# A change to a kernel

A Trainium2 kernel in raw Bass. Each change is traced through the code before it is run; then its result is given, and at the end why.

## The inputs

From the reference program:

~~~python
D_MODEL = 1024
BATCH = 1
SEQ = 512
DEPTH = 1
HEAD_DIM = 64
FOX_HEADS = 8
NSA_HEADS = 8
NSA_KV_HEADS = 2
CMP_BLOCK = 32
CMP_STRIDE = 16
CMP_HIDDEN = 256
SLC_BLOCK = 64
SLC_TOPK = 16
WINDOW = 512
Q_BLOCK = 128
N_GROUPS = 4
EXPERTS_PER_GROUP = 4
N_EXPERTS = N_GROUPS * EXPERTS_PER_GROUP
TOP_K_IN_GROUP = 2
D_EXPERT = 512
RMS_EPS = 1e-6
NEG_INF = -1e30
FORCE_SCORE = 1e4
FOX_W = FOX_HEADS * HEAD_DIM
NSA_W = NSA_HEADS * HEAD_DIM
NSA_KV_W = NSA_KV_HEADS * HEAD_DIM
IN_COLS = (FOX_W, FOX_W, FOX_W, FOX_HEADS,
           NSA_W, NSA_KV_W, NSA_KV_W, NSA_KV_W, NSA_KV_W, NSA_KV_W, NSA_KV_W, 3 * NSA_HEADS,
           D_MODEL, D_MODEL)
D_IN = sum(IN_COLS)
A_HEADS = 8
A_HEAD_DIM = 64
A_WIDTH = A_HEADS * A_HEAD_DIM
DECAY_LORA = 64
ICLR_LORA = 64
DECAY_SCALE = 0.6065306597
GN_EPS = 64e-5
B_HEADS = 8
QK_NOPE_DIM = 64
QK_ROPE_DIM = 32
V_HEAD_DIM = 64
Q_LORA_RANK = 256
KV_LORA_RANK = 128
B_WIDTH = B_HEADS * V_HEAD_DIM
ROPE_THETA = 10000.0
NORM_EPS = 1e-6
def setup_inputs(seed=0):
    out = dict(first_inputs(seed))
    for name, value in second_inputs(seed + 1).items():
        if name != "x":
            out[name + "_2"] = value
    return out
def setup_inputs(seed=0):
    import zlib
    import numpy as np
    out = dict(_drawn_inputs(seed))
    spreads = {}
    factors = {'fox_q_g': 6.794,
     'fox_k_g': 3.632,
     'nsa_q_g': 7.496,
     'nsa_k_g': 5.155,
     'b_router': 8.0,
     'b_gate_2': 23.002,
     'k_k_2': 47.704,
     'gn_bias_2': 57.281,
     'g_q_2': 8.0,
     'g_kv_2': 6.847,
     'w0_2': 3.307,
     'w_decay_up_2': 5.807,
     'w_iclr_up_2': 2.775,
     'k_a_2': 8.0,
     'gn_gain_2': 8.0}
    for name, (base, spread) in spreads.items():
        noise = np.random.default_rng([zlib.crc32(name.encode()), seed]).standard_normal(out[name].shape)
        drawn = base * np.exp(spread * noise) if base else spread * noise
        out[name] = __import__('jax').numpy.asarray(drawn.astype(out[name].dtype))
    for name, factor in factors.items():
        out[name] = (out[name] * factor).astype(out[name].dtype)
    return out
~~~

## The kernel

This version passes the check below. Parts that the changes do not touch are left out, as marked.

~~~python
from contextlib import ExitStack
import numpy as np
import concourse.bass as bass
from concourse import mybir
F32 = mybir.dt.float32
BF16 = mybir.dt.bfloat16
U32 = mybir.dt.uint32
I32 = mybir.dt.int32
ALU = mybir.AluOpType
ACT = mybir.ActivationFunctionType
AX = mybir.AxisListType
EPS = 1e-6
# ... lines 13 to 53 left out
    def __init__(self, eng, own):
        self.eng, self.own, self.n, self.seen = eng, own, 0, {}
    def wait_ge(self, sem, n):
        if self.seen.get(sem.name, 0) < n:
            self.eng.wait_ge(sem, n)
            self.seen[sem.name] = n
    def after(self):
        if self.n:
            self.eng.wait_ge(self.own, self.n)
    def chain(self, f):
        self.after()
        self.n += 1
        return f().then_inc(self.own, 1)
# ... lines 67 to 70 left out
    def __init__(self, banks, rings, full, empty):
        self.banks, self.rings, self.sfull, self.sfree = banks, rings, full, empty
        self.at = {r: 0 for r in rings}
        self.uses = [0] * len(banks)
        self.table = {}
    def take(self, pe, ring, key):
        b = self.rings[ring][self.at[ring] % len(self.rings[ring])]
        self.at[ring] += 1
        assert key not in self.table, key
        self.uses[b] += 1
        self.table[key] = (b, self.uses[b])
        if self.uses[b] > 1:
            pe.wait_ge(self.sfree[b], self.uses[b] - 1)
        return self.banks[b]
    def ap(self, key):
        return self.banks[self.table[key][0]]
    def full(self, key):
        return self.sfull[self.table[key][0]]
    def free(self, key):
        return self.sfree[self.table[key][0]]
    def filled(self, key):
        b, u = self.table[key]
        return self.sfull[b], u
    def drained(self, key):
        b, u = self.table[key]
        return self.sfree[b], u
class Weights:
    def __init__(self, slots, sems):
        self.slots, self.sems, self.count = slots, sems, [0] * len(slots)
        self.table, self.before, self.held, self.ends, self.n = {}, {}, {}, {}, 0
# ... lines 101 to 104 left out
        self.before[name], self.held[s] = self.held.get(s), name
        v = self.slots[s][:, 0:k * cols].rearrange("p (k n) -> p k n", n=cols)
        self.table[name] = (s, v, self.count[s])
    def ap(self, name):
        return self.table[name][1]
    def sem(self, name):
        return self.sems[self.table[name][0]]
    def loaded(self, name):
        return self.sem(name), self.table[name][2]
    def last(self, name, key):
        self.ends[name] = key
    def old(self, name):
        return self.ends[self.before[name]] if self.before[name] else None
class Hand:
    def __init__(self, sem):
        self.sem, self.n = sem, 0
# ... lines 121 to 123 left out
def weave(first, second, take=1, of=1):
    a, b = True, True
    n = 0
    while a or b:
        if a:
            a = next(first, None) is not None
        n += 1
        if b and (n * take % of < take or not a):
            b = next(second, None) is not None
# ... lines 133 to 139 left out
    for _ in steps(items, *stages):
        pass
def after_steps(n, g):
    for _ in range(n):
        yield 1
    yield from g
class Place:
    def __init__(self, t, n, at=0):
        self.t, self.n, self.at = t, n, at
# ... lines 149 to 162 left out
def flat(ap):
    return ap.rearrange("p a b -> p (a b)")
def wcols(w, c0, n, rows=1024):
    return w[0:rows, c0:c0 + n].rearrange("(k p) n -> p k n", p=128)
def build(nc, a, coff, out, xs_dram, ys_dram):
    with ExitStack() as ctx:
        sem = lambda name: ctx.enter_context(nc.semaphore(name))
        pt, vt, st, gt = nc.tensor, nc.vector, nc.scalar, nc.gpsimd
        pe = Eng(nc.tensor, sem("tensor_own"))
        ve = Eng(nc.vector, sem("vector_own"))
        ac = Eng(nc.scalar, sem("scalar_own"))
        po = Eng(nc.gpsimd, sem("gpsimd_own"))
        sy = Eng(nc.sync, sem("sync_own"))
        ncst = sum(v[1] for v in coff.values())
        sb = lambda name, shape, dt=F32: ctx.enter_context(nc.sbuf_tensor(name, shape, dt))
        cst = sb("cst", [128, ncst])
        C = {k: cst[:, o:o + n] for k, (o, n) in coff.items()}
        ident = C["ident"]
# ... lines 181 to 183 left out
        X = sb("X", [128, 4, 1024])
        HT = sb("HT", [128, 8, 512])
        NW = 3
        CAP, OV = 96, 10
# ... lines 188 to 191 left out
        PT = sb("PT", [128, 96])
        BR = sb("BR", [128, 28])
        SM = sb("SM", [128, 1024])
        ARN = 29050
        AR = sb("AR", [128, ARN])
        banks = [ctx.enter_context(nc.psum_tensor(f"pb{i}", [128, 512], F32))[:, :] for i in range(8)]
        P = Psum(banks, {"S": (0, 1, 2), "T": (3, 4, 5), "O": (6, 7)},
                 [sem(f"bank{i}_full") for i in range(8)], [sem(f"bank{i}_free") for i in range(8)])
# ... lines 200 to 223 left out
        s_z = sem("zeros_written")
# ... lines 225 to 256 left out
        s_keep = sem("rows_kept")
# ... lines 258 to 265 left out
        s_feat = sem("features_ready")
        s_sig2 = sem("sigmoids2_ready")
        s_ob = sem("gated_heads_ready")
        s_za = sem("first_gates_ready")
        s_tanh = sem("decay_tanh_ready")
# ... lines 271 to 275 left out
        s_rk = sem("receptance_products_ready")
# ... lines 277 to 284 left out
        s_td = sem("inverses_stored")
# ... lines 286 to 291 stand in the diff
        s_out2 = sem("branch_rows_ready")
# ... lines 293 to 301 left out
        ALLT = range(4)
        mm = pt.matmul
        bar = {"n": 0}
        part = {}
# ... lines 306 to 310 left out
        def rstd_ve(dst, ss, n, m, y, s=1.0, eps=EPS, sem_out=None):
# ... lines 312 to 323 left out
        W = Weights([Wt[:, i, :] for i in range(NW)] + [AR[:, 4096 * i:4096 * i + 4096] for i in range(4)]
                    + [flat(HT), AR[:, 25344:25600]], s_wt)
# ... lines 326 to 340 left out
        W.n = 0
# ... lines 342 to 348 left out
        W.n = 0
# ... lines 350 to 364 left out
        def proj_pe(key, ring, lT, t, nk, w, c0, n):
            s = P.take(pe, ring, key)
            for k in range(nk):
                r = mm(s[:, 0:n], lT[:, k, t * 128:(t + 1) * 128], w[:, k, c0:c0 + n], start=k == 0, stop=k == nk - 1)
            r.then_inc(P.full(key), 1)
# ... lines 370 to 421 left out
            vt.tensor_copy(identb[:, :], C["ident"])
            vt.tensor_scalar(nidentb[:, :], C["ident"], -1.0, None, ALU.mult)
# ... lines 424 to 429 left out
        class Norm:
            def __init__(self, tag, n, gcol, at, junk_at=None, to=HT):
                scr = Place(AR, ARN, at)
                self.tag, self.n, self.gcol, self.to = tag, n, gcol, to
                self.buf = scr.take(2, 1024)
                if junk_at is not None:
                    scr = Place(AR, ARN, junk_at)
                self.junk = scr.take(1024)
                self.ss, self.rs, self.m, self.y = (scr.take(4) for _ in range(4))
# ... lines 439 to 468 left out
            def turned(self, t, e):
                e.wait_ge(*P.drained(("norm", self.tag, t, 0)))
                e.wait_ge(*P.drained(("norm", self.tag, t, 1)))
        class HeadTurn:
            def __init__(self, scr, nh):
                self.sq = [scr.take(nh * 64) for _ in range(2)]
                self.u = [scr.take(512) for _ in range(2)]
                self.nh, self.twice = nh, 8 // nh
                self.sm = [small.take(nh) for _ in range(4)]
                self.na = self.nv = self.np = 0
# ... lines 479 to 519 left out
            def __init__(self, scr, place):
                self.sc = [scr.take(2, 512) for _ in range(3)]
                self.pT = [scr.take(2, 512) for _ in range(2)]
                self.R = scr.take(512)
                self.nm = {i: place.take(8) for i in order_i}
                self.rs = {i: place.take(8) for i in order_i}
                self.ri = [place.take(8) for _ in range(2)]
# ... lines 527 to 641 left out
        def turn4_pe(key, src, n, ring="T"):
# ... lines 643 to 651 left out
        ar = Place(AR, ARN)
# ... lines 653 to 1085 left out
            def __init__(self, tag, n, n_left, names, sums, firsts, after):
                self.tag, self.n, self.nl, self.names, self.after = tag, n, n_left, names, after
                self.S1, self.S2, self.S4 = sums[0:3]
                self.T1, self.T2, self.T4 = sums[3:6]
                self.p1 = firsts
                self.b11, self.b21 = W.ap(names[0])[:, 0:4, :], W.ap(names[0])[:, 4:8, :]
                self.b12, self.b22 = W.ap(names[1])[:, 0:4, :], W.ap(names[1])[:, 4:8, :]
            def key(self, bank, i):
                return (self.tag, bank, i)
            def part(self, j, i):
                return s_part, 8 * self.n + 2 * j + i + 1
            def first(self, i):
                return s_first, 2 * self.n + i + 1
            def read(self, j, i):
                return s_sum7, 6 * self.n + 2 * j + i + 1
            def left(self, j):
                return s_left, 4 * self.nl + j
            def right(self, j):
                return s_right, 4 * self.n + j
# ... lines 1105 to 1126 left out
                def product(bank, l, r, go_on=False):
                    for k in range(4):
                        m = mm(bank, l[:, k, :], r[:, k, :], start=k == 0 and not go_on, stop=k == 3,
                               skip_group_check=go_on)
                    return m
# ... lines 1132 to 1176 left out
            def first_ac(self, i, before):
                ac.wait_ge(*self.part(0, i))
                if before is not None:
                    ac.wait_ge(*P.drained(before.key("y", i)))
                st.copy(self.p1[i], P.ap(self.key("x", i))).then_inc(s_first, 1)
# ... lines 1182 to 1184 left out
        ar = Place(AR, ARN, 3 * 4096)
# ... lines 1186 to 1280 left out
        small.at = smark
# ... lines 1282 to 1558 left out
        ar = Place(AR, ARN, 4 * 4096)
# ... lines 1560 to 1853 left out
        ar = Place(AR, ARN)
        oA = ar.take(4, 512)
# ... lines 1856 to 1868 left out
        norm3 = Norm("n3", 2, 16, 20000)
# ... lines 1870 to 1936 left out
        def rope_ve(dst, src, t, nh, u, sem_out=None):
# ... lines 1938 to 2064 left out
        small2 = Place(SM, 992)
# ... lines 2066 to 2076 left out
        def mla_att_ve():
            def fin(i, key, R):
# ... lines 2079 to 2084 left out
                vt.tensor_tensor(o, o, szT[:, :, i * 128:(i + 1) * 128], ALU.mult).then_inc(s_ob, 1)
# ... lines 2086 to 2090 left out
        ar = Place(AR, ARN, base2)
        rT, kaT, vT, cumT, aT, beT, alT = (ar.take(4, 512) for _ in range(7))
# ... lines 2093 to 2099 stand in the diff
        tail_at = ar.at
# ... lines 2101 to 2124 stand in the diff
            for k in range(8):
                r = mm(s, W.ap(name)[:, k, c0:c0 + 128], HT[:, k, :], start=k == 0, stop=k == 7)
# ... lines 2127 to 2239 stand in the diff
                    ac.wait_ge(s_knm, n - 1)
                st.activation(bufs[n % 2], alT[:, n, :], ACT.Square).then_inc(s_ksq, 1)
            def exponents(n):
                c_ = scs[n % 2]
                ac.wait_ge(s_dec, n + 1)
# ... lines 2245 to 2297 stand in the diff
            ve.chain(lambda: vt.tensor_tensor(q8, m_, y_, ALU.mult))
            ve.chain(lambda: vt.tensor_tensor(q8, q8, y_, ALU.mult))
# ... lines 2300 to 2309 stand in the diff
                for j in range(2):
                    ve.wait_ge(*P.drained(("lora", n, j)))
# ... lines 2312 to 2324 stand in the diff
                ve.after()
# ... lines 2326 to 2334 stand in the diff
                vt.tensor_copy(dend[:, n, :], cumT[:, n, :].rearrange("p (c q) -> p c q", q=32)[:, :, 31])
# ... lines 2336 to 2354 stand in the diff
# ... lines 2355 to 2357 left out
            ve.chain(lambda: vt.memset(flat(Tp)[:, 0:1024:33], 1.0))
        vTM = aT
        xp = Place(X[:, :, :].rearrange("p a b -> p (a b)"), 4096)
# ... lines 2361 to 2365 left out
        Lc, TTc = vp.take(4, 256), vp.take(4, 256)
# ... lines 2367 to 2378 left out
        obp = Place(flat(oB), 2048)
        gnb = obp.take(1024)
        bgr = [obp.take(512) for _ in range(2)]
        mx = Place(AR, ARN, tail_at).take(4, 1024)
        oAT = oBT
        bgate = a["b_gate_2"].unsqueeze(0)
# ... lines 2385 to 2396 stand in the diff
# ... lines 2397 to 2401 left out
        def inverse_sy():
            for hp in range(2):
                sy.wait_ge(*P.drained(("L", hp)))
            nc.sync.dma_start(Ld.rearrange("(t p) f -> p t f", p=128), Lc).then_inc(s_ld, 16)
# ... lines 2406 to 2414 left out
        def inverse_ve():
            ve.wait_ge(s_lp, 128)
            for t0, t1 in rows_of:
                for t in range(t0, t1):
# ... lines 2419 to 2423 left out
                    vt.reduce_sum(Tp[:, 0:t, t], tm, AX.X).then_inc(s_inv, 1)
                yield 1
# ... lines 2426 to 2431 stand in the diff
                s = {i: P.take(pe, "T", ("r", 4 * t + i)) for i in group}
                for j, (l, x) in enumerate(((beTM, Zt), (kaTM, vTM))):
                    for n, hp in heads2:
                        for i in group:
                            q, h = slice(32 * i, 32 * i + 32), 2 * n + hp
# ... lines 2437 to 2441 left out
            for t in ALLT:
# ... lines 2443 to 2450 left out
                for n in range(4):
                    for i in range(4):
                        for j, x in enumerate((alT, rT)):
                            for hp in range(2):
                                k0, c0 = 128 * t + 32 * i, 64 * n + 32 * j
# ... lines 2456 to 2519 left out
                for l, x, w_ in ((RBt, Zt, 0), (AKRK, vTM, 1)):
                    for h in range(8):
                        for i in range(4):
                            q = slice(32 * i, 32 * i + 32)
                            lhs = l[q, h, 32:64] if w_ else l[q, h, q]
# ... lines 2525 to 2529 left out
                for i in range(4):
# ... lines 2531 to 2541 left out
                    if i == 3:
                        pe.wait_ge(*P.drained(("q", t)))
                        for n, hp in heads2:
                            k = slice(64 * hp, 64 * hp + 64)
                            for j in range(4):
                                if 4 * t + j > 0:
                                    q = slice(32 * j, 32 * j + 32)
                                    r = mm(y[hp][q, 64 * n:64 * n + 64], Qt[k, n, q],
                                           Rs[(4 * t + j - 1) % 5][k, n, :], start=False, stop=True, skip_group_check=True)
# ... lines 2551 to 2555 left out
# ... lines 2556 to 2562 stand in the diff
                d4 = drow[:, :, 4 * t:4 * t + 4]
                cs = slice(t * 128, (t + 1) * 128)
# ... lines 2565 to 2577 left out
                gt.tensor_tensor(Qt.rearrange("p n (i q) -> p n i q", q=32),
                                 rT[:, :, cs].rearrange("p n (i q) -> p n i q", q=32), bc(d4, 32),
                                 ALU.mult).then_inc(s_pre, 1)
                for i in range(4):
# ... lines 2582 to 2590 stand in the diff
                    if t > 0:
                        ac.wait_ge(*P.filled(("r", 4 * t - 1)))
                    st.copy(d_, P.ap((nm_, t))).then_inc(P.free((nm_, t)), 1)
# ... lines 2594 to 2598 left out
                st.copy(Bt[:, :, 0:64], v8(P.ap(("al", t)))).then_inc(P.free(("al", t)), 1)
                ac.wait_ge(*P.filled(("akv", t)))
                st.copy(Bt[:, :, 64:128], v8(P.ap(("akv", t)))).then_inc(P.free(("akv", t)), 1)
# ... lines 2602 to 2615 left out
                for i in range(4):
                    b = 4 * t + i
                    if b < 15:
                        ac.wait_ge(*P.filled(("r", b)))
                        st.copy(Rs[b % 5], P.ap(("r", b))[:, 0:256].rearrange("p (n v) -> p n v", v=64)).then_inc(
# ... lines 2621 to 2636 left out
# ... lines 2637 to 2646 stand in the diff
# ... lines 2647 to 2649 left out
                    vt.tensor_tensor(AKRK.rearrange("p (n two) t -> p n two t", two=2)[:, :, hp, :],
                                     P.ap(("akrk", t, hp))[:, 0:256].rearrange("p (n t) -> p n t", t=64),
                                     mid(C["mask32"], 4), ALU.mult).then_inc(P.free(("akrk", t, hp)), 1)
                for hp in range(2):
                    ve.wait_ge(*P.filled(("rb", t, hp)))
                    vt.tensor_tensor(RBt.rearrange("p (n two) t -> p n two t", two=2)[:, :, hp, :],
                                     P.ap(("rb", t, hp)).rearrange("p (n t) -> p n t", t=128),
                                     mid(C["tri32"], 4), ALU.mult).then_inc(P.free(("rb", t, hp)), 1)
# ... lines 2658 to 2725 left out
        def dense_pe(ended):
# ... lines 2727 to 2758 left out
        def dense_ac(ended):
# ... lines 2760 to 2804 left out
        def dense_ve(ended):
# ... lines 2806 to 2942 left out
        def sync_first():
# ... lines 2944 to 2965 left out
            turned = ("mt", uitems[-1])
# ... lines 2967 to 2975 left out
        def tensor_second():
            latent_norm_pe()
            mla_pe()
# ... lines 2979 to 2985 stand in the diff
            mla_ac()
# ... lines 2987 to 2993 stand in the diff
            mla_ve()
# ... lines 2995 to 3005 stand in the diff
        def sync_second():
# ... lines 3007 to 3014 left out
            sy.wait_ge(*P.filled(W.old("lora")))
            nc.sync.dma_start(wl[0:64, :], a["w_decay_up_2"]).then_inc(W.sem("lora"), 16)
            nc.sync.dma_start(wl[64:128, :], a["w_iclr_up_2"]).then_inc(W.sem("lora"), 16)
# ... lines 3018 to 3062 left out
    for key, arr in arrays.items():
# ... lines 3064 to 3070 left out
~~~

## The check

Each version is built for the chip and then run in the instruction-level simulator with its race detector on. The run must end, and the outputs must be finite and agree with the reference within bounds. A version can fail by a data race, a semaphore race, a deadlock, NaN or inf, wrong values, a read of memory that it has not written, or a refusal by the build. The simulator fills memory that was never written with NaN and refuses most reads of bytes that still belong to an earlier tile.

## Change 1, to the kernel above

~~~diff
--- before.py
+++ after.py
@@ -286,6 +286,13 @@
         s_tt = sem("inverses_loaded")
         s_alp = sem("decayed_keys_ready")
         s_app = sem("decays_applied")
+        s_left2 = sem("token_sums_ready")
+        s_right2 = sem("feature_weight_sums_ready")
+        s_part2 = sem("feature_products_ready")
+        s_first2 = sem("first_feature_products_copied")
+        s_sum2 = sem("feature_sums_ready")
+        s_dia = sem("receptance_sums_ready")
+        s_dsb = sem("receptance_sums_copied")
         s_drow = sem("block_decays_ready")
         s_pre = sem("decayed_receptances_ready")
         s_yc = sem("centred_rows_ready")
@@ -2093,7 +2100,8 @@
         ar.take(2048)
         wa = ar.take(512)
         mis_at = ar.at
-        raw = [ar.take(513) for _ in range(2)]
+        p1s, p5s2 = ar.take(2, 256), ar.take(2, 256)
+        ar.take(2)
         dif = [ar.take(512) for _ in range(2)]
         bufs = [ar.take(512) for _ in range(2)]
         dia = ar.take(4, 8)
@@ -2101,24 +2109,25 @@
         nrm = ar.take(3, 512)
         res = ar.take(512)
         scs = [ar.take(512) for _ in range(2)]
-        sel = small2.take(4, 2)
+        sel = small2.take(4, 8)
         dmid, dend, drow = small2.take(4, 16), small2.take(4, 16), small2.take(4, 16)
         hs8 = C["hs8"].rearrange("p (n h) -> p n h", h=8)
         hb8 = C["hb8"].rearrange("p (n q) -> p n q", q=128)
         m_, y_, q8 = nrm[0:8, 0, :], nrm[0:8, 1, :], nrm[0:8, 2, :]
         wl = W.ap("lora")[:, 0, :]
-        feat_order = [12, 4, 5, 6, 7, 0, 8, 1, 9, 2, 10, 3, 11]
+        feat_order = [12, 4, 5, 6, 7, 0, 1, 2, 3, 8, 9, 10, 11]
         feat_at = {n: i for i, n in enumerate(feat_order)}
         feat_to = {12: wa}
         for n in range(4):
             feat_to[n], feat_to[4 + n], feat_to[8 + n] = rT[:, n, :], kaT[:, n, :], vT[:, n, :]
-        def rwkv_zero_po():
-            po.wait_ge(s_ob, 4)
-            gt.memset(raw[0][:, 0:1], 0.0).then_inc(s_z, 1)
-            gt.memset(raw[1][:, 0:1], 0.0).then_inc(s_z, 1)
+        def feature_sums_po():
+            token_sums_po()
+            keys7.right_po()
             po.chain(lambda: gt.memset(res, 1.0))
             po.after()
             gt.memset(res.rearrange("p (c q) -> p c q", q=32)[:, :, 0:1], 0.0).then_inc(s_z, 1)
+            for u in units[1:]:
+                u.right_po()
         def feature_pe(name, c0, n):
             pe.wait_ge(*W.loaded(name))
             s = P.take(pe, "S", ("feat", n))
@@ -2127,113 +2136,251 @@
             r.then_inc(P.full(("feat", n)), 1)
             W.last(name, ("feat", n))
         def feature_ac(n):
+            ac.wait_ge(*P.filled(("feat", n)))
+            st.copy(feat_to[n], P.ap(("feat", n))).then_inc(P.free(("feat", n)), 1)
+        def shift_ve(n):
             i = feat_at[n]
-            ac.wait_ge(*P.filled(("feat", n)))
-            if i > 1:
-                ac.wait_ge(s_feat, i - 1)
-            st.copy(raw[i % 2][:, 1:513], P.ap(("feat", n))).then_inc(P.free(("feat", n)), 1)
-        def feature_ve(n):
-            i = feat_at[n]
-            b, d = raw[i % 2], dif[i % 2]
-            ve.wait_ge(s_z, 4)
-            ve.wait_ge(*P.drained(("feat", n)))
-            ve.chain(lambda: vt.tensor_tensor(d, b[:, 0:512], b[:, 1:513], ALU.subtract))
+            f, d = feat_to[n], dif[i % 2]
             ve.after()
-            vt.scalar_tensor_tensor(out=feat_to[n], in0=d, scalar=PT[:, 24 + n:25 + n], in1=b[:, 1:513],
-                                    op0=ALU.mult, op1=ALU.add).then_inc(s_feat, 1)
+            vt.tensor_scalar(d[:, 0:1], f[:, 0:1], -1.0, None, ALU.mult)
+            ve.chain(lambda: vt.tensor_tensor(d[:, 1:512], f[:, 0:511], f[:, 1:512], ALU.subtract))
+            ve.after()
+            vt.scalar_tensor_tensor(out=f, in0=d, scalar=PT[:, 24 + n:25 + n], in1=f, op0=ALU.mult,
+                                    op1=ALU.add).then_inc(s_feat, 1)
+        token_sums = [Place(flat(X[:, :, :]), 4096, 1024 * j).take(4, 256) for j in range(4)]
+        weight_sums = [Place(AR, ARN, at).take(4, 256) for at in (2048, 3072, 27170)]
+        p6s2 = Place(AR, ARN, 28194).take(2, 256)
+        dsb = flat(p6s2)[0:8, :]
+        class Quarters:
+            def __init__(self, tag, n, dst, by_rows, before):
+                self.tag, self.n, self.by_rows, self.before = tag, n, by_rows, before
+                w = W.ap(tag)
+                self.b11, self.b21, self.b12, self.b22 = (w[:, 4 * k:4 * k + 4, 256 * c:256 * c + 256]
+                                                          for c in range(2) for k in range(2))
+                lo, hi = slice(0, 256), slice(256, 512)
+                self.c11, self.c22 = dst[:, 0:2, lo], dst[:, 2:4, hi]
+                self.c12, self.c21 = dst[:, 2:4, lo], dst[:, 0:2, hi]
+                if by_rows:
+                    self.c12, self.c21 = self.c21, self.c12
+            def key(self, bank):
+                return (self.tag, bank)
+            def view(self, bank):
+                return P.ap(self.key(bank)).rearrange("p (i q) -> p i q", q=256)
+            def part(self, j):
+                return s_part2, 4 * self.n + j + 1
+            def first(self):
+                return s_first2, self.n + 1
+            def read(self, j):
+                return s_sum2, 3 * self.n + j + 1
+            def right(self, j):
+                return s_right2, 4 * self.n + j
+            def right_po(self):
+                t1, t2, t4 = weight_sums
+                b = self.before
+                po.wait_ge(*W.loaded(self.tag))
+                if b is not None:
+                    po.wait_ge(*b.part(1))
+                gt.tensor_tensor(t1, self.b12, self.b11, ALU.subtract).then_inc(s_right2, 1)
+                if b is not None:
+                    po.wait_ge(*b.part(2))
+                po.wait_ge(*self.right(1))
+                gt.tensor_tensor(t2, self.b22, t1, ALU.subtract).then_inc(s_right2, 1)
+                gt.tensor_tensor(self.b12, self.b22, self.b12, ALU.subtract).then_inc(s_right2, 1)
+                if b is None:
+                    po.wait_ge(s_ob, 4)
+                else:
+                    po.wait_ge(*P.filled(b.key("y")))
+                po.wait_ge(*self.right(2))
+                gt.tensor_tensor(t4, self.b21, t2, ALU.subtract).then_inc(s_right2, 1)
+            def product(self, bank, s, t, go_on=False):
+                for i in range(2):
+                    o, q = bank[:, 256 * i:256 * i + 256], slice(128 * i, 128 * i + 128)
+                    for k in range(4):
+                        lhs, rhs = (s[:, k, q], t[:, k, :]) if self.by_rows else (t[:, k, q], s[:, k, :])
+                        m = mm(o, lhs, rhs, start=k == 0 and not go_on, stop=k == 3, skip_group_check=go_on)
+                return m
+            def p1_pe(self):
+                pe.wait_ge(*W.loaded(self.tag))
+                self.product(P.take(pe, "S", self.key("x")), HT[:, 0:4, 0:256], self.b11).then_inc(s_part2, 1)
+            def p5_pe(self):
+                pe.wait_ge(s_left2, 1)
+                pe.wait_ge(*self.right(1))
+                self.product(P.take(pe, "S", self.key("z")), token_sums[0], weight_sums[0]).then_inc(s_part2, 1)
+            def p2_pe(self):
+                pe.wait_ge(*self.first())
+                self.product(P.ap(self.key("x")), HT[:, 4:8, 0:256], self.b21, True).then_inc(P.full(self.key("x")), 1)
+            def p6_pe(self):
+                pe.wait_ge(s_left2, 2)
+                pe.wait_ge(*self.right(2))
+                self.product(P.take(pe, "S", self.key("y")), token_sums[1], weight_sums[1]).then_inc(s_part2, 1)
+            def p3_pe(self):
+                pe.wait_ge(s_left2, 3)
+                pe.wait_ge(*self.read(0))
+                self.product(P.ap(self.key("z")), token_sums[3], self.b22, True).then_inc(P.full(self.key("z")), 1)
+            def p7_pe(self):
+                pe.wait_ge(s_left2, 4)
+                pe.wait_ge(*self.right(3))
+                pe.wait_ge(*self.read(1))
+                self.product(P.ap(self.key("y")), token_sums[2], self.b12, True).then_inc(s_part2, 1)
+            def p4_pe(self):
+                pe.wait_ge(*self.right(4))
+                pe.wait_ge(*self.read(2))
+                self.product(P.ap(self.key("y")), HT[:, 4:8, 256:512], weight_sums[2], True).then_inc(
+                    P.full(self.key("y")), 1)
+                W.last(self.tag, self.key("y"))
+            def first_ac(self):
+                if self.before is not None:
+                    ac.wait_ge(*P.drained(self.before.key("y")))
+                ac.wait_ge(*self.part(0))
+                st.copy(p1s, self.view("x")).then_inc(s_first2, 1)
+            def c11_ac(self):
+                ac.wait_ge(*P.filled(self.key("x")))
+                st.copy(self.c11, self.view("x")).then_inc(P.free(self.key("x")), 1)
+            def p5_ve(self):
+                ve.wait_ge(*self.first())
+                ve.wait_ge(*self.part(1))
+                vt.tensor_tensor(p5s2, self.view("z"), p1s, ALU.add).then_inc(s_sum2, 1)
+            def p6_ve(self):
+                ve.wait_ge(*self.part(2))
+                vt.tensor_tensor(p6s2, self.view("y"), p1s, ALU.add).then_inc(s_sum2, 1)
+            def c12_ve(self):
+                ve.wait_ge(*self.read(1))
+                ve.wait_ge(*P.filled(self.key("z")))
+                vt.tensor_tensor(self.c12, self.view("z"), p6s2, ALU.add).then_inc(P.free(self.key("z")), 1)
+            def c22_ve(self):
+                ve.wait_ge(*self.read(0))
+                ve.wait_ge(*self.part(3))
+                vt.tensor_tensor(self.c22, self.view("y"), p5s2, ALU.add).then_inc(s_sum2, 1)
+            def c21_ve(self):
+                ve.wait_ge(*P.filled(self.key("y")))
+                vt.tensor_tensor(self.c21, self.view("y"), p1s, ALU.add).then_inc(P.free(self.key("y")), 1)
+                ve.wait_ge(*self.read(2))
+                for bank in "xzy":
+                    ve.wait_ge(*P.drained(self.key(bank)))
+        units = []
+        for n, (tag, dst) in enumerate((("rk", kaT), ("rr", rT), ("rv", vT), ("z_a", oA))):
+            units.append(Quarters(tag, n, dst, tag == "z_a", units[-1] if units else None))
+        keys7, recs7, vals7, gate7a = units
+        def token_sums_po():
+            s1, s2, s3, s4 = token_sums
+            a11, a21, a12, a22 = HT[:, 0:4, 0:256], HT[:, 0:4, 256:512], HT[:, 4:8, 0:256], HT[:, 4:8, 256:512]
+            for t in ALLT:
+                norm3.turned(t, po)
+            po.wait_ge(s_keep, 16)
+            gt.tensor_tensor(s1, a21, a22, ALU.add).then_inc(s_left2, 1)
+            po.wait_ge(s_left2, 1)
+            gt.tensor_tensor(s2, s1, a11, ALU.subtract).then_inc(s_left2, 1)
+            po.wait_ge(s_left2, 2)
+            gt.tensor_tensor(s4, a12, s2, ALU.subtract).then_inc(s_left2, 1)
+            gt.tensor_tensor(s3, a11, a21, ALU.subtract).then_inc(s_left2, 1)
         def features_pe():
             feature_pe("wa", 0, 12)
-            for n in range(2):
-                feature_pe("rk", 128 * n, 4 + n)
-            pe.wait_ge(*W.loaded("lora"))
-            pe.wait_ge(s_tanh, 1)
-            for n in range(4):
+            def lora(n):
+                pe.wait_ge(*W.loaded("lora"))
+                pe.wait_ge(s_tanh, 1)
                 for j, p0 in enumerate((0, 64)):
                     s = P.take(pe, "O", ("lora", n, j))
                     mm(s, wl[p0:p0 + 64, n * 128:(n + 1) * 128], wa[p0:p0 + 64, :], start=True,
                        stop=True).then_inc(P.full(("lora", n, j)), 1)
-            W.last("lora", ("lora", 3, 1))
-            for n in range(2, 4):
-                feature_pe("rk", 128 * n, 4 + n)
-            feature_pe("rr", 0, 0)
-            s = P.take(pe, "O", "key_norms")
-            for n in range(4):
+                W.last("lora", ("lora", n, 1))
+            def key_norm(n):
+                s = P.take(pe, "O", "key_norms") if n == 0 else P.ap("key_norms")
                 pe.wait_ge(s_ksq, n + 1)
-                r = mm(s[0:8, :], hs8[:, n, :], bufs[n % 2], start=n == 0, stop=n == 3)
+                r = mm(s[0:8, :], hs8[:, n, :], bufs[n % 2], start=n == 0, stop=n == 3, skip_group_check=True)
                 r.then_inc(P.full("key_norms") if n == 3 else s_knm, 1)
-            def receptance(n):
-                feature_pe("rr", 128 * n, n)
-            def value(n):
-                feature_pe("rv", 128 * n, 8 + n)
             def key_scale(n):
                 pe.wait_ge(s_kiv, 1)
                 s = P.take(pe, "O", ("key_scale", n))
                 mm(s, hb8[0:8, n, :], y_, start=True, stop=True).then_inc(P.full(("key_scale", n)), 1)
-            def products(n):
-                pe.wait_ge(s_rk, n + 1)
-                s = P.take(pe, "T", ("dia", n))
-                for t in ALLT:
-                    r = mm(s[:, 2 * t:2 * t + 2], bufs[n % 2][:, t * 128:(t + 1) * 128], sel[:, n, :],
-                           start=True, stop=True)
-                r.then_inc(P.full(("dia", n)), 1)
-            def first_gate(t):
-                pe.wait_ge(*W.loaded("z_a"))
-                proj_pe(("za", t), "S", HT, t, 8, W.ap("z_a"), 0, 512)
-                W.last("z_a", ("za", t))
-            def turn_v(n):
+            k, r, v, z = units
+            k.p1_pe()
+            k.p5_pe()
+            k.p2_pe()
+            k.p6_pe()
+            k.p3_pe()
+            k.p7_pe()
+            lora(0)
+            k.p4_pe()
+            r.p1_pe()
+            lora(1)
+            r.p5_pe()
+            lora(2)
+            r.p2_pe()
+            lora(3)
+            r.p6_pe()
+            key_norm(0)
+            key_norm(1)
+            r.p3_pe()
+            key_norm(2)
+            key_norm(3)
+            r.p7_pe()
+            v.p1_pe()
+            r.p4_pe()
+            v.p5_pe()
+            v.p2_pe()
+            key_scale(0)
+            v.p6_pe()
+            key_scale(1)
+            v.p3_pe()
+            key_scale(2)
+            v.p7_pe()
+            key_scale(3)
+            z.p1_pe()
+            v.p4_pe()
+            z.p5_pe()
+            receptance_sums_pe(0)
+            z.p2_pe()
+            z.p6_pe()
+            receptance_sums_pe(1)
+            z.p3_pe()
+            z.p7_pe()
+            receptance_sums_pe(2)
+            z.p4_pe()
+        def receptance_sums_pe(n):
+            pe.wait_ge(s_rk, n + 1)
+            s = P.take(pe, "T", "dia") if n == 0 else P.ap("dia")
+            r = mm(s[0:8, :], sel[:, n, :], bufs[n % 2], start=n == 0, stop=n == 3, skip_group_check=True)
+            r.then_inc(P.full("dia") if n == 3 else s_dia, 1)
+        def turn_v_pe():
+            for n in range(4):
                 pe.wait_ge(s_feat, feat_at[8 + n] + 1)
                 s = P.take(pe, "T", ("vt", n))
                 for t in ALLT:
                     r = pt.transpose(s[:, t * 128:(t + 1) * 128], vT[:, n, t * 128:(t + 1) * 128], ident)
                 r.then_inc(P.full(("vt", n)), 1)
-            def block_products():
-                pe.wait_ge(s_app, 4)
-                s = [P.take(pe, "T", ("L", hp)) for hp in range(2)]
-                for t in ALLT:
-                    for n in range(4):
-                        for i in range(4):
-                            for hp in range(2):
-                                q, c0, h = slice(128 * t + 32 * i, 128 * t + 32 * i + 32), 128 * t + 32 * n, 64 * hp
-                                r = mm(s[hp][32 * i:32 * i + 32, c0:c0 + 32], alT[h:h + 64, n, q], beT[h:h + 64, n, q],
-                                       start=True, stop=True)
-                                if (t, n, i) == (3, 3, 3):
-                                    r.then_inc(P.full(("L", hp)), 1)
-            value(0)
-            receptance(1)
-            value(1)
-            key_scale(0)
-            receptance(2)
-            products(0)
-            value(2)
-            key_scale(1)
-            receptance(3)
-            products(1)
-            value(3)
-            key_scale(2)
-            first_gate(0)
-            products(2)
-            key_scale(3)
-            first_gate(1)
-            products(3)
-            first_gate(2)
+        def turn_v_ac():
+            ac.wait_ge(s_app, 4)
             for n in range(4):
-                turn_v(n)
-            block_products()
-            first_gate(3)
+                ac.wait_ge(*P.filled(("vt", n)))
+                st.copy(vTM[:, :, n * 128:(n + 1) * 128],
+                        P.ap(("vt", n)).rearrange("p (t c) -> p t c", c=128)).then_inc(P.free(("vt", n)), 1)
+        def block_products_pe():
+            pe.wait_ge(s_app, 4)
+            s = [P.take(pe, "T", ("L", hp)) for hp in range(2)]
+            for t in ALLT:
+                for n in range(4):
+                    for i in range(4):
+                        for hp in range(2):
+                            q, c0, h = slice(128 * t + 32 * i, 128 * t + 32 * i + 32), 128 * t + 32 * n, 64 * hp
+                            r = mm(s[hp][32 * i:32 * i + 32, c0:c0 + 32], alT[h:h + 64, n, q], beT[h:h + 64, n, q],
+                                   start=True, stop=True)
+                            if (t, n, i) == (3, 3, 3):
+                                r.then_inc(P.full(("L", hp)), 1)
+        def block_products_ac():
+            for hp in range(2):
+                ac.wait_ge(*P.filled(("L", hp)))
+                st.copy(Lc.rearrange("p t (n two s) -> p (t n) two s", two=2, s=32)[:, :, hp, :],
+                        P.ap(("L", hp)).rearrange("p (t s) -> p t s", s=32)).then_inc(P.free(("L", hp)), 1)
         def features_ac():
             ac.wait_ge(s_ob, 4)
             feature_ac(12)
             ac.wait_ge(s_feat, 1)
             st.activation(wa[0:64, :], wa[0:64, :], ACT.Tanh).then_inc(s_tanh, 1)
-            for n in range(2):
-                feature_ac(4 + n)
-            for n in range(4):
+            def lora(n):
                 for j, (col, d_) in enumerate(((37, cumT), (41, aT))):
                     ac.wait_ge(*P.filled(("lora", n, j)))
                     st.activation(d_[:, n, :], P.ap(("lora", n, j)), ACT.Sigmoid,
                                   bias=PT[:, col + n:col + n + 1]).then_inc(P.free(("lora", n, j)), 1)
-            for n in range(2, 4):
-                feature_ac(4 + n)
             def squares(n):
                 ac.wait_ge(s_key, n + 1)
                 if n > 1:
@@ -2245,53 +2392,55 @@
                 st.activation(aT[:, n, :], aT[:, n, :], ACT.Exp, scale=-DECAY)
                 st.activation(cumT[:, n, :], c_, ACT.Exp, scale=-DECAY)
                 st.activation(c_, c_, ACT.Exp, scale=DECAY).then_inc(s_exp, 1)
-            def first_gate(t):
-                ac.wait_ge(*P.filled(("za", t)))
-                st.copy(oA[:, t, :], P.ap(("za", t))).then_inc(P.free(("za", t)), 1)
+            k, r, v, z = units
+            k.first_ac()
+            k.c11_ac()
+            lora(0)
+            r.first_ac()
             squares(0)
+            lora(1)
             squares(1)
-            feature_ac(0)
+            lora(2)
+            r.c11_ac()
+            lora(3)
             squares(2)
             squares(3)
             ac.wait_ge(*P.drained("key_norms"))
             st.activation(y_, m_, ACT.Sqrt, scale=float(2.0 ** 40)).then_inc(s_krt, 1)
-            for n in (8, 1, 9, 2):
-                feature_ac(n)
+            v.first_ac()
+            v.c11_ac()
             exponents(0)
-            feature_ac(10)
-            feature_ac(3)
+            z.first_ac()
             exponents(1)
-            feature_ac(11)
-            first_gate(0)
+            z.c11_ac()
             exponents(2)
-            first_gate(1)
             exponents(3)
             st.activation(dmid, dmid, ACT.Exp, scale=-DECAY).then_inc(s_mid, 1)
-            first_gate(2)
-            ac.wait_ge(s_app, 4)
-            for n in range(4):
-                ac.wait_ge(*P.filled(("vt", n)))
-                st.copy(vTM[:, :, n * 128:(n + 1) * 128],
-                        P.ap(("vt", n)).rearrange("p (t c) -> p t c", c=128)).then_inc(P.free(("vt", n)), 1)
-            for hp in range(2):
-                ac.wait_ge(*P.filled(("L", hp)))
-                st.copy(Lc.rearrange("p t (n two s) -> p (t n) two s", two=2, s=32)[:, :, hp, :],
-                        P.ap(("L", hp)).rearrange("p (t s) -> p t s", s=32)).then_inc(P.free(("L", hp)), 1)
-            first_gate(3)
-            for t in ALLT:
-                ac.wait_ge(*P.drained(("za", t)))
+            for bank in "xzy":
+                ac.wait_ge(*P.drained(z.key(bank)))
+            ac.wait_ge(*z.read(2))
             st.activation(oA, oA, ACT.Silu).then_inc(s_za, 1)
         def features_ve():
-            feature_ve(12)
+            k, r, v, z = units
+            ve.wait_ge(*P.drained(("feat", 12)))
+            shift_ve(12)
             for n in range(4):
-                vt.tensor_scalar(sel[:, n, :], C["hsel"], PT[:, 53 + n:54 + n], None, ALU.mult)
+                vt.tensor_scalar(sel[:, n, :], hs8[:, n, :], PT[:, 53 + n:54 + n], None, ALU.mult)
+            k.p5_ve()
+            k.p6_ve()
+            k.c12_ve()
+            k.c22_ve()
+            k.c21_ve()
             for n in range(4):
-                feature_ve(4 + n)
+                shift_ve(4 + n)
                 ve.wait_ge(s_feat, feat_at[4 + n] + 1)
                 vt.tensor_scalar(alT[:, n, :], kaT[:, n, :], PT[:, 45 + n:46 + n], None, ALU.mult).then_inc(s_key, 1)
-            feature_ve(0)
+            r.p5_ve()
+            r.p6_ve()
+            r.c12_ve()
             ve.wait_ge(*P.filled("key_norms"))
             vt.tensor_scalar(m_, P.ap("key_norms")[0:8, :], 1e-24, None, ALU.max).then_inc(P.free("key_norms"), 1)
+            r.c22_ve()
             ve.wait_ge(s_krt, 1)
             ve.chain(lambda: vt.reciprocal(y_, y_))
             ve.chain(lambda: vt.tensor_scalar(y_, y_, float(2.0 ** 20), None, ALU.mult))
@@ -2300,10 +2449,9 @@
             ve.chain(lambda: vt.tensor_scalar(q8, q8, -0.5, 1.5, ALU.mult, ALU.add))
             ve.after()
             vt.tensor_tensor(y_, y_, q8, ALU.mult).then_inc(s_kiv, 1)
-            def chain(n):
-                kn, be, k_, r_, cm_ = alT[:, n, :], beT[:, n, :], kaT[:, n, :], rT[:, n, :], cumT[:, n, :]
-                b, c_ = bufs[n % 2], scs[n % 2]
-                c4 = c_.rearrange("p (c q) -> p c q", q=32)
+            def keys(n):
+                kn, be, k_ = alT[:, n, :], beT[:, n, :], kaT[:, n, :]
+                b = bufs[n % 2]
                 ve.wait_ge(s_key, n + 1)
                 ve.wait_ge(*P.filled(("key_scale", n)))
                 vt.tensor_tensor(kn, P.ap(("key_scale", n)), kn, ALU.mult).then_inc(P.free(("key_scale", n)), 1)
@@ -2312,13 +2460,17 @@
                 ve.wait_ge(*P.drained(("key_scale", n)))
                 ve.chain(lambda: vt.tensor_tensor(be, kn, aT[:, n, :], ALU.mult))
                 if n > 1:
-                    ve.wait_ge(*P.filled(("dia", n - 2)))
+                    ve.wait_ge(s_dia, n - 1)
                 ve.chain(lambda: vt.tensor_scalar(b, aT[:, n, :], 1.0, PT[:, 49 + n:50 + n], ALU.subtract, ALU.mult))
                 ve.chain(lambda: vt.scalar_tensor_tensor(out=k_, in0=b, scalar=1.0, in1=k_, op0=ALU.add, op1=ALU.mult))
+            def decays(n):
+                k_, r_, cm_ = kaT[:, n, :], rT[:, n, :], cumT[:, n, :]
+                b, c_ = bufs[n % 2], scs[n % 2]
+                c4 = c_.rearrange("p (c q) -> p c q", q=32)
                 ve.wait_ge(s_feat, feat_at[n] + 1)
                 ve.after()
                 vt.tensor_tensor(b, r_, k_, ALU.mult).then_inc(s_rk, 1)
-                ve.wait_ge(s_z, 5)
+                ve.wait_ge(s_z, 3)
                 ve.chain(lambda: vt.tensor_tensor_scan(c_, res, cm_, 0.0, ALU.mult, ALU.add))
                 ve.chain(lambda: vt.tensor_copy(dmid[:, n, :], c4[:, :, 15]))
                 ve.chain(lambda: vt.tensor_tensor(c4, c4, bc(dmid[:, n, :], 32), ALU.subtract))
@@ -2326,9 +2478,9 @@
                 vt.tensor_tensor(aT[:, n, :], c_, cm_, ALU.subtract).then_inc(s_dec, 1)
             def apply(n):
                 c_ = scs[n % 2]
-                ve.wait_ge(*P.filled(("dia", n)))
-                vt.tensor_copy(dia[:, :, 2 * n:2 * n + 2], P.ap(("dia", n))[:, 0:8].rearrange(
-                    "p (t c) -> p t c", c=2)).then_inc(P.free(("dia", n)), 1)
+                ve.wait_ge(s_rk, n + 1)
+                if n < 3:
+                    ve.wait_ge(s_dia, n + 1)
                 ve.wait_ge(s_exp, n + 1)
                 vt.scalar_tensor_tensor(out=alT[:, n, :], in0=alT[:, n, :], scalar=-1.0, in1=aT[:, n, :],
                                         op0=ALU.mult, op1=ALU.mult)
@@ -2336,19 +2488,35 @@
                 vt.tensor_tensor(rT[:, n, :], rT[:, n, :], cumT[:, n, :], ALU.mult)
                 vt.tensor_tensor(beT[:, n, :], beT[:, n, :], c_, ALU.mult)
                 vt.tensor_tensor(kaT[:, n, :], kaT[:, n, :], c_, ALU.mult).then_inc(s_app, 1)
-            for n in (8, 1, 9):
-                feature_ve(n)
-            chain(0)
-            feature_ve(2)
+            r.c21_ve()
+            shift_ve(0)
+            v.p5_ve()
+            for n in range(1, 4):
+                shift_ve(n)
+            keys(0)
+            v.p6_ve()
+            decays(0)
+            v.c12_ve()
+            keys(1)
+            v.c22_ve()
+            decays(1)
             apply(0)
-            feature_ve(10)
-            chain(1)
-            feature_ve(3)
+            v.c21_ve()
+            shift_ve(8)
+            z.p5_ve()
+            shift_ve(9)
+            keys(2)
+            shift_ve(10)
+            shift_ve(11)
+            z.p6_ve()
+            decays(2)
+            z.c12_ve()
             apply(1)
-            feature_ve(11)
-            chain(2)
+            z.c22_ve()
+            keys(3)
+            z.c21_ve()
+            decays(3)
             apply(2)
-            chain(3)
             apply(3)
             ve.wait_ge(s_mid, 1)
             ve.wait_ge(s_app, 4)
@@ -2385,12 +2553,14 @@
         v8 = lambda x: x.rearrange("p (h d) -> p h d", d=64)
         mu8, va8, rs8c, m8, y8 = (small2.take(8) for _ in range(5))
         rows_of = [(1, 10), (10, 14), (14, 17), (17, 19), (19, 21), (21, 23)] + [(t, t + 1) for t in range(23, 32)]
-        load_steps, store_steps = 2, 4
+        lead_steps, load_steps, store_steps = 4, 2, 4
         heads2 = [(n, hp) for n in range(4) for hp in range(2)]
         Ld = ys_dram[0:128, :].rearrange("(u p) (x f) -> (u p x) f", p=32, f=256)
         Td = ys_dram[128:256, :].rearrange("(u p) (x f) -> (u p x) f", p=32, f=256)
         blocks_of = lambda d, h: d.rearrange("(c t) (h s) -> h c t s", t=32, s=32)[h]
         def chunk_start_po():
+            for bank in "xzy":
+                po.wait_ge(*P.filled(units[-1].key(bank)))
             gt.dma_start(gnb[:, 0:512], a["gn_gain_2"].unsqueeze(0).to_broadcast([128, 512])).then_inc(s_gn, 16)
             gt.dma_start(gnb[:, 512:1024], a["gn_bias_2"].unsqueeze(0).to_broadcast([128, 512])).then_inc(s_gn, 16)
             for c in range(2):
@@ -2426,6 +2596,18 @@
         def chunks_pe(ended):
             def ch(x, n, hp, k0, k1):
                 return x[64 * hp:64 * hp + 64, n, k0:k1]
+            for _ in range(lead_steps):
+                yield 1
+            receptance_sums_pe(3)
+            turn_v_pe()
+            yield 1
+            block_products_pe()
+            yield 1
+            pe.wait_ge(s_dsb, 1)
+            s = P.take(pe, "T", "diT")
+            for t in ALLT:
+                r = pt.transpose(s[:, 8 * t:8 * t + 8], dsb[:, t * 128:(t + 1) * 128], ident[0:8, 0:8])
+            r.then_inc(P.full("diT"), 1)
             for _ in range(load_steps + len(rows_of)):
                 yield 1
             def own(t, group):
@@ -2556,7 +2738,6 @@
                 ended[t] = True
                 yield 1
         def chunks_po():
-            po.wait_ge(s_keep, 16)
             po.wait_ge(s_app, 4)
             po.wait_ge(s_drow, 1)
             for t in ALLT:
@@ -2582,9 +2763,19 @@
                     gt.tensor_tensor(Mt[:, i], mid(C["eye64"], 4), bc(drow[:, :, 4 * t + i], 64),
                                      ALU.mult).then_inc(s_pre, 1)
         def chunks_ac(ended):
+            for _ in range(lead_steps):
+                yield 1
+            turn_v_ac()
+            yield 1
+            ac.wait_ge(*P.filled("dia"))
+            ac.wait_ge(*P.drained(units[-1].key("z")))
+            st.copy(dsb, P.ap("dia")[0:8, :]).then_inc(s_dsb, 1)
+            block_products_ac()
+            yield 1
             for _ in range(load_steps + len(rows_of)):
                 yield 1
-            ac.wait_ge(s_keep, 16)
+            for bank in "xzy":
+                ac.wait_ge(*P.filled(units[-1].key(bank)))
             for t in ALLT:
                 for nm_, d_ in (("be", beTM), ("ka", kaTM)):
                     ac.wait_ge(*P.filled((nm_, t)))
@@ -2637,10 +2828,13 @@
                 ended[t] = True
                 yield 1
         def chunks_ve(ended):
+            for _ in range(lead_steps + 2):
+                yield 1
             for _ in range(load_steps):
                 yield 1
+            ve.wait_ge(*P.filled("diT"))
+            vt.tensor_copy(dia, P.ap("diT")[:, 0:32].rearrange("p (t h) -> p t h", h=8)).then_inc(P.free("diT"), 1)
             yield from inverse_ve()
-            ve.wait_ge(s_keep, 16)
             for t in ALLT:
                 yield 1
                 for hp in range(2):
@@ -2979,7 +3173,7 @@
             mla_att_pe()
             features_pe()
             ended = {}
-            weave(dense_pe(ended), chunks_pe(ended), 5, 7)
+            weave(dense_pe(ended), chunks_pe(ended), 3, 4)
             last_pe()
         def scalar_second():
             latent_norm_ac()
@@ -2987,7 +3181,7 @@
             mla_att_ac()
             features_ac()
             ended = {}
-            weave(dense_ac(ended), chunks_ac(ended), 5, 7)
+            weave(dense_ac(ended), chunks_ac(ended), 3, 4)
             last_ac()
         def vector_second():
             latent_norm_ve()
@@ -2995,11 +3189,11 @@
             mla_att_ve()
             features_ve()
             ended = {}
-            weave(dense_ve(ended), chunks_ve(ended), 5, 7)
+            weave(dense_ve(ended), chunks_ve(ended), 3, 4)
             last_ve()
         def gpsimd_second():
             add_rows_po()
-            rwkv_zero_po()
+            feature_sums_po()
             chunk_start_po()
             chunks_po()
             last_po()
~~~

### Trace

1. The diff, hunk by hunk.
- Seven new semaphores: s_left2, s_right2, s_part2, s_first2, s_sum2, s_dia, s_dsb.
- `raw` gives way to p1s and p5s2 (512 floats each) plus 2; `sel` grows to (4, 8); feat_order changes.
- `feature_sums_po` replaces `rwkv_zero_po`; two s_z increments go.
- `shift_ve` works in place on feat_to[n].
- token_sums lie in X; weight_sums in AR at 2048, 3072, 27170; p6s2 and dsb at 28194.
- `Quarters`: seven products in three ring "S" banks x, z, y, with continued accumulation.
- New orders on PE, ACT, DVE; one bank "dia" of ring "T" replaces four; new key "diT".
- The chunks generators gain lead steps; s_keep waits go; the weave becomes 3, 4.

2. Space. 512 + 512 + 2 = 1026 = 2 × 513, so later offsets stay. 27170 + 1024 = 28194 and 28194 + 512 = 28706, under ARN 29050. `sel` adds 24 floats to small2 (992); its total is left out, as are the other users of AR 2048 to 4095 and 27170 upward.

3. Accumulation in bank x. `product` writes both halves of one bank: i = 0 to columns 0:256, i = 1 to 256:512, with `start=k == 0 and not go_on`. Both outputs cover all 128 partitions, since lhs has 128 columns. The Trainium skill, "PSUM — Partial Sum Buffer", states that a first matmul clears the written-bits of the whole 2 KiB bank on the quadrants it writes, keeps the data, and that a later matmul without the flag overwrites where the bit is clear.
- p1_pe, i = 0, k = 0: clears all bits, sets 0:256; k = 1 to 3 add.
- p1_pe, i = 1, k = 0: start is true again, so the bits of 0:256 are cleared; 256:512 is set and summed.
- After p1_pe the data of both halves is right, so `st.copy(p1s, ...)` copies a correct P1.
- p2_pe has go_on true, so start is false throughout. At i = 0, k = 0 the bits of 0:256 are clear: the matmul overwrites P1. Columns 0:256 end as P2 alone; columns 256:512 end as P1 + P2.

Does some line restore the lost half? `c11_ac` copies `self.view("x")` straight to c11, with no addition of p1s. So c11[:, 0, :] lacks the contraction over model rows 0:512.

4. Banks z and y. p5_pe leaves 0:256 of z clear; p3_pe overwrites it, so c12 = z + p6s2 lacks P5 in half 0. p6_pe leaves 0:256 of y clear; p7_pe overwrites it, so c22 and then c21 lack P6 in half 0, while p4_pe adds onto P7 correctly. Half of every quarter of kaT, rT, vT and oA misses a full product. The values are finite. `skip_group_check=go_on` is set on these matmuls, so the group check is switched off by the line itself. The older class at line 1085 has `product(bank, l, r)` with a single start per call over the bank passed in; its callers are left out.

5. The algebra, were the bits kept: s1 = a21 + a22, s2 = s1 − a11, s3 = a11 − a21, s4 = a12 − s2; t1 = b12 − b11, t2 = b22 − t1, t3 = b22 − b12, t4 = b21 − t2. C11 = P1 + P2, C12 = P5 + P3 + P6 + P1, C22 = P6 + P7 + P5 + P1, C21 = P6 + P7 + a22·t4 + P1. token_sums[3] is s4 and [2] is s3, with s_left2 3 and 4 in that order. This matches the Winograd form, so step 3 is the numeric fault.

6. Ring "S" (banks 0, 1, 2 in rotation). Each unit takes x, z, y. `v.p1_pe()` comes before `r.p4_pe()` and takes r's x bank, freed by `r.c11_ac`, which needs only r.p2. `v.p5_pe` takes r's z, freed by `r.c12_ve`. `k.p1_pe`, `k.p5_pe` take banks of earlier phases, left out. No cycle here.

7. Bank sharing between engines. p2_pe waits `first()`, p3_pe `read(0)`, p7_pe `read(1)`, p4_pe `read(2)`; each reader waits the matching part count 4n + j + 1. s_part2 is raised in the order p1, p5, p6, p7 per unit, and v.p1 (count 9) follows r.p7 (count 8). `first_ac` overwrites p1s after `P.drained(before.key("y"))`, the last p1s read. p5s2 and p6s2 rewrites follow the waits closing `c21_ve`. Ordered.

8. Ring "O" (banks 6, 7). Each lora(n) takes both. lora(1) on PE needs ACT lora(0), which precedes `r.first_ac`; r.p1 is already issued. key_norms needs ACT lora(3, 0); squares(2) waits s_knm 1, raised by key_norm(0), which waits s_ksq 1. key_scale(0) waits s_kiv: DVE reaches the reciprocal after `r.c22_ve`, needing r.p7, issued earlier. key_scale(2) needs `keys(0)`, placed after `v.p5_ve` and before `v.p6_ve`; key_scale(3) needs `keys(1)`, after `v.c12_ve` (v.p3, issued). All waits are met.

9. s_dia. `apply(0)` waits s_dia 1, which PE raises after `z.p5_pe`. Before it: v.p4 needs `v.c22_ve` (ahead of apply(0)); z.p1 needs `v.c11_ac`; z.p5 needs `v.c12_ve` and right(1) of z, which needs v.part(1). None needs `v.c21_ve`. apply(0) also waits s_exp 1, and exponents(0) precedes `z.first_ac`. z.p2 then follows v.c21_ve. `keys(2)` waits s_dia 1 before rewriting bufs[0]; `apply(1)` and `keys(3)` wait s_dia 2, raised after z.p6, which needs v.c21_ve. `apply(2)` waits 3, raised after z.p7. keys(0) rewrites bufs[0] after key_scale(0) is filled, which follows the key_norms drain. The chain closes.

10. Ring "T" (3 banks). Takes: dia (A), vt0 (B), vt1 (C), vt2 (A). `P.free("dia")` is never raised: the copy reads `st.copy(dsb, P.ap("dia")[0:8, :]).then_inc(s_dsb, 1)`. `take` for vt2 runs `pe.wait_ge(self.sfree[b], self.uses[b] - 1)`, and uses[b] − 1 counts dia's use. With A used u times including dia, sfree[A] tops out at u − 1 before vt2, while vt2 waits for u. The next increment on that semaphore is the drain of vt2 itself, which waits for vt2 filled. Does a printed line raise it? A search of the diff for "dia" finds `P.take`, `P.ap`, `P.full`, `P.filled` only; the key "dia" is new, so unchanged code cannot free it. Even a free on that copy would come late, as `turn_v_ac()` precedes it and waits on vt2. `dense_pe` is left out; its takes in the four lead steps could move the rotation, but the next taker of A is whichever "T" take comes third after dia, and vt0 to vt3, L0, L1 guarantee one. PE stops there for ever.

11. Remaining places. `ve.wait_ge(s_z, 3)` is 5 − 2, matching the removed memsets. The removed s_keep waits are replaced by `po.wait_ge(s_keep, 16)` in `token_sums_po`, on which everything later depends. `shift_ve` reads f after the drains in `c21_ve`, or for 12 after `P.drained(("feat", 12))`; its first `tensor_scalar` is unchained but precedes a chained instruction. GpSimd operands are all SBUF; each DVE add has one PSUM input. The transpose into diT is fp32, 8 partitions in, legal in shape.

12. Weighing. Two faults are certain. The overwritten halves of step 3 happen first but show only when outputs are compared; being finite, they could overflow later only by chance. The unfreed bank of step 10 stops PE in `turn_v_pe` or just before, so no output is reached. A race on reused AR or X bytes rests on lines left out. The forecast is a deadlock.

Verdict before the run: it deadlocks (chance of passing: 2 in 100).

### Result

The version deadlocked.

~~~text
DeadlockException: Deadlock detected!
simulate(): machine quiescent with 23 timeline(s) still parked — deadlock:
  core 0 I-10707: parked on SemWait { wait: SyncWait { sync_type: semaphore, id: 110, ant_name: Some("bank5_full"), wait_mode: sem_ge_imm, wait_value: Some(93), wait_reg: None }, receive_overhead_ns: 8 }
  core 0 I-11571: parked on SemWait { wait: SyncWait { sync_type: semaphore, id: 112, ant_name: Some("bank7_full"), wait_mode: sem_ge_imm, wait_value: Some(37), wait_reg: None }, receive_overhead_ns: 7 }
  core 0 I-12222: parked on SemWait { wait: SyncWait { sync_type: semaphore, id: 216, ant_name: Some("inverse_rows_ready"), wait_mode: sem_ge_imm, wait_value: Some(31), wait_reg: None }, receive_overhead_ns: 8 }
[cut]
~~~

## Trying a fix

Step 10 found it: `bank5_full` 93 is likely `turn_v_ac` awaiting vt2 in the unfreed "dia" bank; `bank7_full` 37 and `inverse_rows_ready` 31 likely wait downstream. The copy must free the bank before `turn_v_ac`. Step 3's second `start` in each bank is mended too.

~~~diff
--- before.py
+++ after.py
@@ -293,5 +293,4 @@
         s_sum2 = sem("feature_sums_ready")
         s_dia = sem("receptance_sums_ready")
-        s_dsb = sem("receptance_sums_copied")
         s_drow = sem("block_decays_ready")
         s_pre = sem("decayed_receptances_ready")
@@ -2198,5 +2197,6 @@
                     for k in range(4):
                         lhs, rhs = (s[:, k, q], t[:, k, :]) if self.by_rows else (t[:, k, q], s[:, k, :])
-                        m = mm(o, lhs, rhs, start=k == 0 and not go_on, stop=k == 3, skip_group_check=go_on)
+                        m = mm(o, lhs, rhs, start=i == 0 and k == 0 and not go_on, stop=k == 3,
+                               skip_group_check=go_on or i > 0)
                 return m
             def p1_pe(self):
@@ -2604,5 +2604,5 @@
             block_products_pe()
             yield 1
-            pe.wait_ge(s_dsb, 1)
+            pe.wait_ge(*P.drained("dia"))
             s = P.take(pe, "T", "diT")
             for t in ALLT:
@@ -2766,9 +2766,9 @@
             for _ in range(lead_steps):
                 yield 1
+            ac.wait_ge(*P.filled("dia"))
+            ac.wait_ge(*P.drained(units[-1].key("z")))
+            st.copy(dsb, P.ap("dia")[0:8, :]).then_inc(P.free("dia"), 1)
             turn_v_ac()
             yield 1
-            ac.wait_ge(*P.filled("dia"))
-            ac.wait_ge(*P.drained(units[-1].key("z")))
-            st.copy(dsb, P.ap("dia")[0:8, :]).then_inc(s_dsb, 1)
             block_products_ac()
             yield 1
~~~

The copy needs only `receptance_sums_pe(3)` and z's drain, so vt2 gets its bank, and `P.drained("dia")` still orders dsb before the diT transposes. One start per bank clears all its bits; the second half then overwrites first and adds later, so P1, P5 and P6 survive. Left-out "T" takes in the dense lead steps, or left-out users of the AR and X bytes, could still fail it. Chance of passing: 66 in 100.

The patched version passed the check.

The pass confirms the hunks together: the run ends and the values agree. Neither the freed bank nor the single `start` was tested alone, and nothing was run on a chip. The bank readings guess at left-out lines, as "likely" admits. The patch cures both faults and keeps the change. It puts the V copies behind the "dia" copy, though TensorE already fills "dia" first.

## Why change 1 failed

The deadlock rule comes from the code: `take` counts every earlier use of a bank in `self.uses[b] - 1`, so each key whose bank is taken again must be freed once by its reader. Before the change `apply` did so, with `.then_inc(P.free(("dia", n)), 1)`. A chip would hang too: the Trainium skill, "Debugging Trainium Hangs", lists unsatisfiable semaphore waits as a cause.

The rule for the second `start` is step 3's, from the skill's PSUM page: while a sum in a bank and quadrant is still to be continued, no other matmul there may have the first-matmul flag. `feature_pe` kept it before the change, with one accumulation over a bank.

The trace in hindsight. Step 10 decided it, and its remark that a free placed after `turn_v_ac()` comes late matches the repair's move. Steps 2, 6, 10 and 12 rested on left-out lines (small2's total, reused AR and X bytes, earlier takes, `dense_pe`). The pass of the patched version settles, in the simulator, the space and race doubts and the wait chains of steps 6 to 9, which it keeps. Steps 3 and 4 were not run alone; the patched version changes the line they blame.

To carry over. When a change adds a key to a ring of PSUM banks and its bank is taken again, check that a reader raises that key's free semaphore, and that on the reader's engine this comes before any wait on the bank's next taker. When one bank holds two accumulations in disjoint columns of the same quadrants, and the first is still to be continued after the second has begun, check that only the first matmul issued there has `start`.
